# A change to a kernel

A Trainium2 kernel in raw Bass. Each change is traced through the code before it is run; then its result is given, and at the end why.

## The inputs

From the reference program:

~~~python
D_MODEL = 1024
BATCH = 1
SEQ = 1024
DEPTH = 2
N_A = max(1, DEPTH // 2)
N_B = DEPTH - N_A
D_CONV = D_MODEL
CONV_K = 3
N_HEADS = 16
HEAD_DIM = D_MODEL // N_HEADS
D_ATTN = N_HEADS * HEAD_DIM
Q_BLOCK = 128
EPS = 1e-6
DEPTH_2 = 1
HEAD_DIM_2 = 64
SWA_HEADS = 8
SWA_KV_HEADS = 2
SWA_GROUP = SWA_HEADS // SWA_KV_HEADS
WINDOW = 128
DIFF_HEADS = 4
DIFF_VDIM = 2 * HEAD_DIM_2
BLOCK = 128
D_FF = 2816
CONV_WIDTH = 3
RMS_EPS = 1e-6
NEG_INF = -1e30
SWA_Q = SWA_HEADS * HEAD_DIM_2
SWA_KV = SWA_KV_HEADS * HEAD_DIM_2
DIFF_QK = DIFF_HEADS * 2 * HEAD_DIM_2
DIFF_V = DIFF_HEADS * DIFF_VDIM
IN_COLS = SWA_Q + 2 * SWA_KV + 2 * DIFF_QK + DIFF_V + 2 * D_MODEL
_drawn_inputs = setup_inputs
def setup_inputs(seed=0):
    out = dict(first_inputs(seed))
    for name, value in second_inputs(seed + 1).items():
        if name != "x":
            out[name + "_2"] = value
    return out
def setup_inputs(seed=0):
    import zlib
    import numpy as np
    out = dict(_drawn_inputs(seed))
    spreads = {}
    factors = {'a_mod_b': 3.803,
     'a_norm_g': 3.612,
     'kv_mod_b': 8.0,
     'kv_norm_g': 8.0,
     'b_mod_b': 8.0,
     'b_norm_g': 8.0,
     'final_norm_g': 2.803,
     'norm1_g_2': 8.0,
     'swa_sinks_2': 200.0,
     'diff_subln_g_2': 45.981,
     'norm2_g_2': 8.0,
     'conv_b_2': 25.121,
     'final_g_2': 22.742}
    for name, (base, spread) in spreads.items():
        noise = np.random.default_rng([zlib.crc32(name.encode()), seed]).standard_normal(out[name].shape)
        drawn = base * np.exp(spread * noise) if base else spread * noise
        out[name] = __import__('jax').numpy.asarray(drawn.astype(out[name].dtype))
    for name, factor in factors.items():
        out[name] = (out[name] * factor).astype(out[name].dtype)
    return out
~~~

## The kernel

This version passes the check below. Parts that the changes do not touch are left out, as marked.

~~~python
from contextlib import ExitStack
import numpy as np
import concourse.bass as bass
from concourse import mybir
F32 = mybir.dt.float32
F32R = mybir.dt.float32r
ALU = mybir.AluOpType
ACT = mybir.ActivationFunctionType
AX_X = mybir.AxisListType.X
P = 128
T = 1024
D = 1024
KC = D // P
HALF = T // 2
# ... lines 15 to 64 left out
U_KV = U_AOUT + 2 * KC
U_QZ = U_KV + 2 * KC
# ... lines 67 to 96 left out
P1, P2, P6, P5, P7, P4, P3 = range(7)
# ... lines 98 to 128 left out
SWA_STEPS = 2 * SWA_HEADS
# ... lines 130 to 185 left out
        before = [used[b] for b in takes if used[b] is not None]
# ... lines 187 to 193 left out
def program(nc, a, out, known):
    names = {}
    ctx = ExitStack()
    with ctx:
# ... lines 198 to 200 left out
        KIB = 1024
        AT_X, AT_A, AT_B = base, base + 32 * KIB, base + 96 * KIB
        AT_W = base + 160 * KIB
        AT_M = AT_W + 24 * KIB
        AT_C = AT_M + 20 * KIB
        def at(name, offset, shape, dt=F32):
            return nc.alloc_sbuf_tensor_at(name, [P] + shape, dt, offset=offset)
        X = at("X", AT_X, [KC, T])
        opA = at("opA", AT_A, [2, KC, T], F32R)
# ... lines 210 to 218 left out
        small = at("small", AT_C + 2560, [100])
# ... lines 220 to 230 left out
        hn = at("hn", AT_M + 8 * KIB, [2, HALF])
# ... lines 232 to 309 left out
        def hn_of(n, x):
            if n in ("n1", "n2"):
                hf, j = divmod(x, KC)
                return opBf[:, 0, j, HALF:T] if hf else opBf[:, j // QK, j % QK, 0:HALF]
            return hn[:, x % 2, :]
# ... lines 315 to 379 left out
        pe_done, act_done, dve_done, pool_done = sem("pe_done"), sem("act_done"), sem("dve_done"), sem("pool_done")
# ... lines 381 to 406 left out
        def now(s):
            return total.get(id(s), 0)
        def step(s, *name, by=1):
# ... lines 410 to 415 stand in the diff
            return dve_done if u in SPLIT_BY_DVE else pool_done
        def reader(u):
# ... lines 418 to 421 left out
            on_act = (range(U_KV + KC, U_QZ), range(U_QZ + KC, U_BOUT), range(U_IN2 + 13, U_BRANCH))
# ... lines 423 to 434 left out
        LAMS, SUBG, NSINK, MX, RS, RI, QS = 37, 38, 39, 47, 63, 79, 95
# ... lines 436 to 448 left out
        def second_loads(sp):
# ... lines 450 to 455 left out
            def diff_keys(q):
                j, m = diff_map(q)
                slot = key_slot(q)
                if q == 1:
                    sp.wait_ge(pe_done, at("seven", U_IN2, LAST_IN2, P3))
# ... lines 461 to 468 left out
            def swa_keys_values(g):
                if g:
                    sp.wait_ge(pe_done, at("seven", U_IN2, LAST_IN2, P3))
# ... lines 472 to 506 left out
            sp.wait_ge(pe_done, at("seven", U_IN2, LAST_IN2, P7))
            sp.wait_ge(dve_done, at("seven_w", U_IN2, LAST_IN2, P3))
# ... lines 509 to 515 left out
            sp.wait_ge(pe_done, at("seven", U_IN2, LAST_IN2, P3))
# ... lines 517 to 577 left out
        def stick_pe(pe):
            def scores(n):
# ... lines 580 to 587 left out
                for k0 in range(0, (i + 1) * P, HALF):
# ... lines 589 to 591 left out
                    last = k0 + width == (i + 1) * P
# ... lines 593 to 790 left out
        def stick_act(act):
            for n in range(STICK_ITEMS + OUT_LAG + 1):
# ... lines 793 to 805 left out
                if 0 <= m < STICK_ITEMS:
                    for p in range(stick_item(m)[1] // NQ + 1):
# ... lines 808 to 814 left out
                        act.activation(dst, src, ACT.Copy).then_inc(act_done, 1)
                        step(act_done, "stick_hi", c)
        def second_act(act):
            act.preload_act_table_set("natural_log_exp_and_others")
            def exps(x):
                n, hf = divmod(x, 2)
                act.wait_ge(dve_done, at("sec_p", x, 0))
                for b in range(NQ):
                    c = x % 4 * 4 + b
                    p = prob[x % PROBS][:, b * 2 * P:(b + 1) * 2 * P]
                    act.activation(p, p, ACT.Exp, bias=small[:, MX + c:MX + c + 1], scale=-2.0 ** -(n + 1),
                                   accum_out=small[:, RS + c:RS + c + 1]).then_inc(act_done, 1)
                    step(act_done, "sec_e", x, 0)
                c = x % 4 * 4
                act.activation(small[:, RI + c:RI + c + 4], small[:, MX + c:MX + c + 4],
                               ACT.Exp, bias=small[:, SINK + n:SINK + n + 1]).then_inc(act_done, 1)
                step(act_done, "sec_e", x, 0)
            def rows_exp(x):
# ... lines 833 to 835 left out
                for m in (1, 0):
# ... lines 837 to 839 left out
                    act.activation(p, p, ACT.Exp, bias=small[:, MX + c:MX + c + 1], scale=-1.0,
                                   accum_out=small[:, RS + c:RS + c + 1]).then_inc(act_done, 1)
                    step(act_done, "sec_e", x, m)
            def copies(x):
                for p in range(second_pieces(x)):
# ... lines 845 to 849 left out
                    act.activation(copy_slot(x, p), PS[:, turn_bank(c), 0:piece_width(x, p)], ACT.Copy).then_inc(act_done, 1)
                    step(act_done, "sec_aT", x, p)
            def swa_high(x):
# ... lines 853 to 855 left out
                act.activation(opA[:, 0, j, hf * HALF:(hf + 1) * HALF], PS[:, 6 + hf, :], ACT.Copy).then_inc(act_done, 1)
                step(act_done, "swa_hi", j, hf)
            def square(h):
                x = items_of(h)[-1]
                act.wait_ge(pe_done, at("sec_pv", x, second_pieces(x) - 1))
                if h == LAST_HALF:
                    act.wait_ge(dve_done, at("sec_n", STEPS - PAIRS))
                elif h:
                    act.wait_ge(dve_done, at("sec_o", h - 1))
                act.activation(half_tile(h)[:, 0, :], PS[:, 6 + h % 2, :], ACT.Square).then_inc(act_done, 1)
                step(act_done, "sec_sq", h)
# ... lines 867 to 876 left out
            def diff_high(h):
                j, hf = divmod(h, 2)
                act.wait_ge(dve_done, at("sec_o", h))
                act.activation(opA[:, 0, 4 + j, hf * HALF:(hf + 1) * HALF], half_tile(h)[:, 1, :], ACT.Copy).then_inc(act_done, 1)
# ... lines 881 to 924 left out
        def second_dve(dve):
            def swa_probs(x):
                n, hf = divmod(x, 2)
                m = small[:, MX + x % 4 * 4:MX + x % 4 * 4 + 4]
# ... lines 929 to 932 left out
                else:
                    dve.wait_ge(pool_done, at("seven_sum", U_IN2, LAST_IN2, P3))
                    for row in range(2):
                        dve.wait_ge(act_done, at("in2_used", in2_unit(LAST_IN2, row)))
                for b in range(NQ):
                    k = slice(b * 2 * P, (b + 1) * 2 * P)
                    dve.tensor_tensor_reduce(out=prob[x % PROBS][:, k], in0=bias[:, hf, k],
                                             in1=banks(2 * (x % 2))[:, k], scale=1.0,
# ... lines 941 to 946 stand in the diff
            def diff_probs(x):
# ... lines 948 to 954 left out
                for m in (1, 0):
# ... lines 956 to 972 left out
                    dve.tensor_tensor_reduce(out=pair[(x - SWA_STEPS) % PAIRS][m][:, 0:w], in0=bias[:, 0, T - w:],
                                             in1=PS[:].rearrange("p b t -> p (b t)")[:, bank * HALF:bank * HALF + w],
                                             scale=1.0, scalar=-MASKED * 1e3, op0=ALU.add, op1=ALU.min,
                                             accum_out=small[:, c:c + 1]).then_inc(dve_done, 1)
# ... lines 977 to 993 stand in the diff
                    step(dve_done, "sec_n", x)
            def combine_reciprocal(x):
                c = x % 4 * 4
                dve.wait_ge(act_done, at("sec_e", x, 0))
                dve.reciprocal(small[:, RI + c + 1:RI + c + 2], small[:, RS + c + 1:RS + c + 2]).then_inc(dve_done, 1)
                step(dve_done, "sec_r", x)
            def combine(x):
                c, w = x % 4 * 4, (diff_item(x)[1] + 1) * P
                r, f = small[:, RI + c + 1:RI + c + 2], small[:, RI + c:RI + c + 1]
                p0, p1 = (pair[(x - SWA_STEPS) % PAIRS][m][:, 0:w] for m in range(2))
                dve.wait_ge(dve_done, at("sec_r", x))
                dve.scalar_tensor_tensor(out=f, in0=r, scalar=small[:, LAMS:LAMS + 1], in1=small[:, RS + c:RS + c + 1],
# ... lines 1006 to 1008 left out
                dve.scalar_tensor_tensor(out=p0, in0=p1, scalar=f, in1=p0, op0=ALU.mult, op1=ALU.add).then_inc(dve_done, 1)
                step(dve_done, "sec_n", x)
            def swa_low(x):
# ... lines 1012 to 1014 left out
                dve.tensor_tensor(opA[:, 1, j, t], PS[:, 6 + hf, :], opA[:, 0, j, t].bitcast(F32),
# ... lines 1016 to 1044 left out
        def _(sp):
# ... lines 1046 to 1073 left out
            sp.dma_start(small[:, SINK:SINK + 8], a["swa_sinks_2"].to_broadcast([P, 8])).then_inc(vec_in[1], 16)
# ... lines 1075 to 1077 left out
            def mod_loads(pieces):
                for n in pieces:
# ... lines 1080 to 1088 left out
                    if n == EARLY_PIECES:
                        sp.wait_ge(pe_done, at("v_T", U_QZ - 1))
# ... lines 1091 to 1118 left out
            def reload_half_spilled(q, j):
                for hf in range(2):
                    sp.wait_ge(x_half[hf], at("x_half", q, hf))
                if q == U_FFN:
                    sp.wait_ge(pe_done, at("seven", q, SEVENS[q] - 1, P3))
# ... lines 1124 to 1255 left out
        def _(pool):
# ... lines 1257 to 1277 left out
            def split(u):
                s = u % 2
                chunks = UNITS[u][3]
                raw, hi, lo = w_raw[:, s, 0:chunks], w_hi[:, s, 0:chunks], w_lo[:, s, 0:chunks]
                if u in OPENING:
                    raw, hi, lo = blocks(u)
# ... lines 1284 to 1289 left out
                if u in APART:
                    raw, hi, lo = blocks(u)
# ... lines 1292 to 1303 left out
                pool.tensor_copy(hi, raw).then_inc(pool_done, 1)
                step(pool_done)
                pool.wait_ge(pool_done, now(pool_done))
                pool.tensor_tensor(lo, raw, hi.bitcast(F32), ALU.subtract).then_inc(pool_done, 1)
                step(pool_done, "split", u)
            def stick_consts():
                pool.wait_ge(x_out, at("x_out", 0))
                pool.wait_ge(pe_done, at("v_T", U_QZ - 1))
# ... lines 1312 to 1334 left out
            def stick_pool():
                def finish(j, hf):
# ... lines 1337 to 1340 left out
                    pool.tensor_copy(opA[:, 0, j, t], s_o[:, hf, :]).then_inc(pool_done, 1)
# ... lines 1342 to 1358 left out
            def second_pool():
                far = -MASKED * 512
                for hf in range(2):
                    w = bias[:, hf, :].rearrange("p (b k) -> p b k", b=NQ)
                    pool.wait_ge(pe_done, at("seven", U_IN2, LAST_IN2 - 1, P7))
# ... lines 1364 to 1379 left out
                for g in range(2):
                    if g:
                        pool.wait_ge(pe_done, at("seven", U_IN2, LAST_IN2, P3))
                    else:
                        pool.wait_ge(pe_done, at("seven", U_IN2, LAST_IN2, P5))
                        pool.wait_ge(dve_done, at("seven_w", U_IN2, LAST_IN2, P3))
# ... lines 1386 to 1400 left out
                def own_scale(x):
# ... lines 1402 to 1404 left out
                    pool.wait_ge(act_done, at("sec_e", x, 0))
# ... lines 1406 to 1408 left out
                def square_eps(h):
# ... lines 1410 to 1412 left out
                    pool.tensor_tensor(squares_of, squares_of,
                                       diff_diag[:, NQ * (h % 2):NQ * (h % 2) + NQ, :], ALU.add).then_inc(pool_done, 1)
                    step(pool_done, "sec_sq_eps", h)
                def low(h):
# ... lines 1417 to 1420 left out
                    pool.tensor_tensor(opA[:, 1, 4 + j, t], half_tile(h)[:, 1, :], opA[:, 0, 4 + j, t].bitcast(F32),
# ... lines 1422 to 1443 left out
            def weight_sums(q, i):
                a11, a12, a21, a22 = (seven_raw(i, r, k) for r in range(2) for k in range(2))
                for which, in0, in1, op in ((P5, a21, a22, ALU.add), (P6, seven_sum(P5), a11, ALU.subtract),
                                            (P7, a11, a21, ALU.subtract), (P3, a12, seven_sum(P6), ALU.subtract)):
                    pool.wait_ge(seven_in[i % 2], at("seven_in", q, i))
                    if i:
                        pool.wait_ge(dve_done, at("seven_w", q, i - 1, which))
# ... lines 1451 to 1457 stand in the diff
                if u == U_BOUT:
# ... lines 1459 to 1470 left out
        def _(pe):
# ... lines 1472 to 1483 left out
            def unit(u, op_in, ready=None, turned=None, norms=()):
# ... lines 1485 to 1490 left out
                if u == APART[2]:
                    pe.wait_ge(act_done, at("v_hi", U_QZ - 1))
# ... lines 1493 to 1598 left out
            def down(hf, g, n):
# ... lines 1600 to 1604 left out
                if hf == 1 and g == 0:
                    pe.wait_ge(dve_done, at("x_new", "fin2", n - 2, 1) if n >= 2 else at("x_new", "fin2", n * 2 + 5, 0))
# ... lines 1607 to 1626 left out
            def column_sums(hf):
                pe.wait_ge(dve_done, at("sq_add", "fin2", KC - 1, hf))
# ... lines 1629 to 1633 left out
            def turn_row(tb):
                pe.wait_ge(dve_done, at("x_new", "fin2", KC - 1, tb // NQ))
# ... lines 1636 to 1721 left out
            for n in range(KC):
# ... lines 1723 to 1728 left out
                for hf in range(2):
                    rhs = lambda part, k: opA[:, part, k, hf * HALF:(hf + 1) * HALF]
# ... lines 1731 to 1735 left out
            quad(U_FFN, opA, "n2", ("n2",))
# ... lines 1737 to 1754 left out
        def _(act):
            def act_norm(n, hf):
# ... lines 1757 to 1763 stand in the diff
                    act.wait_ge(act_done, now(act_done))
                    act.activation(M[3][:, t], M[3][:, t], ACT.Exp, scale=-0.5).then_inc(act_done, 1)
# ... lines 1766 to 1772 stand in the diff
                    act.wait_ge(act_done, now(act_done))
                    act.activation(M[1][:, t], M[1][:, t], ACT.Exp, scale=-0.5).then_inc(act_done, 1)
                    step(act_done, "rstd", n, hf)
            def act_v(u, x):
# ... lines 1777 to 1780 left out
                if u < U_IN2:
# ... lines 1782 to 1788 stand in the diff
            def act_v_hi(u, x):
# ... lines 1790 to 1796 stand in the diff
                act.wait_ge(act_done, at("v_hi", u))
                act.dma_start(dst, vplain[:, u % 2, 0, :]).then_inc(v_stored[u % 2], 16)
                step(v_stored[u % 2], "v_stored", u, by=16)
            def act_hn(n, x, shift):
# ... lines 1801 to 1819 stand in the diff
                if u in ASIDE:
                    act.wait_ge(pe_done, at("unit", QUADS[u - ASIDE[u]] + KC - 1, 0))
                elif u - 2 in ASIDE:
# ... lines 1823 to 1829 stand in the diff
                act.preload_act_table_set("natural_log_exp_and_others")
                for i in range(2 * KC):
# ... lines 1832 to 1834 left out
                    square(norms[0], j, hf)
                    if i == KC:
# ... lines 1837 to 1850 stand in the diff
                        x = hf * KC + j
                        if x == 4 and n != "b":
                            act_norm(n, 1)
                        if x == 3 and n == "b":
                            act_v(U_QZ - 1, KC - 1)
                        if x == 11 and n == "b":
# ... lines 1857 to 1863 stand in the diff
                if n != "a":
                    act.wait_ge(dve_done, at("x_new", n, j, hf))
                if j >= 2 and n == "a":
                    act.wait_ge(pe_done, at("square_sum", KC * hf + j - 2))
                elif j >= 2:
# ... lines 1869 to 1882 stand in the diff
            act.wait_ge(act_done, now(act_done))
            act.activation(small[:, SILU_C:SILU_C + 16], cols[:, 0:16], ACT.Silu).then_inc(act_done, 1)
            step(act_done, "silu_c")
            for n in range(2 * KC):
                hf, j = divmod(n, KC)
                act.wait_ge(pe_done, at("x_T", n))
                act.wait_ge(act_done, now(act_done))
                act.activation(X[:, j, hf * HALF:(hf + 1) * HALF], PS[:, n % 4, :], ACT.Copy).then_inc(act_done, 1)
                step(act_done, "x_set", n)
                square("a", j, hf)
            act.preload_act_table_set("natural_log_exp_and_others")
            act_norm("a", 0)
            act_parts("a", A_SHIFT)
            act.wait_ge(dve_done, at("lam_sum"))
            act.wait_ge(act_done, now(act_done))
            act.activation(small[:, LAM + 2:LAM + 4], small[:, LAM:LAM + 2], ACT.Exp).then_inc(act_done, 1)
            step(act_done, "lam_exp")
            for j in range(KC):
                u = U_AIN + 4 * j
                for hf in range(2):
# ... lines 1903 to 1905 left out
                    act.wait_ge(act_done, at("hi", "a", 15))
                    act.wait_ge(dve_done, at("lo", "a", 15))
                    act.wait_ge(act_done, now(act_done))
                    act.activation(cs[:, hf, :], PS[:, bank(u, hf), :], ACT.Copy).then_inc(act_done, 1)
# ... lines 1910 to 1918 left out
                for hf in range(2):
                    act.wait_ge(dve_done, at("yz", j, hf))
                    act.wait_ge(act_done, now(act_done))
                    act.activation(opB[:, 0, j, hf * HALF:(hf + 1) * HALF], yt[:, hf, :], ACT.Copy).then_inc(act_done, 1)
                    step(act_done, "yh", j, hf)
            act_half_stage("kv", U_KV, KV_SHIFT, ("kv",))
            def weight_high(q, i, which):
# ... lines 1926 to 1935 left out
                else:
                    act.wait_ge(x_half[which == P3], at("x_half", q, int(which == P3)))
                    act.wait_ge(dve_done, at("xn", NORM_OF[q], 2 * KC - 1))
                if (q, i, which) == (U_IN2, LAST_IN2, P7):
                    act.wait_ge(dve_done, at("seven_w", q, i, P5))
                    act.wait_ge(pool_done, at("seven_sum", q, i, P3))
                act.activation(seven_weight(q, i, which, 0), seven_source(i, which), ACT.Copy).then_inc(act_done, 1)
                step(act_done, "seven_hi", q, i, which)
            def token_high(q, which, c):
# ... lines 1945 to 1947 left out
                act.activation(token_part(which, 0, c), token_sum(which, c), ACT.Copy).then_inc(act_done, 1)
                step(act_done, "token_hi", q, which, c)
            def snap(q, i, n):
                act.wait_ge(pe_done, at("seven", q, i, (P1, P6, P7)[n]))
# ... lines 1952 to 1965 left out
                act.activation(block_tile(q, i, 1)[:, 0:HALF] if n == 2 else M[1][:, n * HALF:(n + 1) * HALF],
                               PS[:, seven_bank(i, P1), :], ACT.Copy).then_inc(act_done, 1)
                step(act_done, "snap", q, i, n)
            def in2_copy(i, row):
                u = in2_unit(i, row)
                act.wait_ge(pe_done, at("unit", u, 1))
                act.wait_ge(dve_done, at("lo", "n1", 2 * KC - 1))
                act.activation(block_tile(U_IN2, i, row)[:], banks(bank(u, 0)), ACT.Copy).then_inc(act_done, 1)
                step(act_done, "in2_copy", u)
            def in2_use(i, row):
# ... lines 1976 to 1986 left out
                if kind == "value":
                    act.wait_ge(pe_done, at("v_T", u))
                    first = seven_bank(i, P1) + 2 * row
                    act.activation(in2_plain(row), PS[:, first:first + 2, :], ACT.Copy).then_inc(act_done, 1)
# ... lines 1991 to 1994 left out
                else:
                    act.activation(in2_stage(row, 0), halves_of(tile[:]), ACT.Copy, scale=in2_scale(in2_place(u))).then_inc(act_done, 1)
# ... lines 1997 to 2014 left out
            def in2_act():
# ... lines 2016 to 2051 left out
                weight_high(q, 1, P7)
# ... lines 2053 to 2055 left out
                for i in range(1, SEVENS[q]):
# ... lines 2057 to 2059 left out
                    weight_high(q, i, P3)
# ... lines 2061 to 2074 left out
                    weight_high(q, i + 1, P7)
# ... lines 2076 to 2078 left out
                    in2_store(SEVENS[q] - 1, row)
            def act_hl(u, former, scale):
# ... lines 2081 to 2087 stand in the diff
                act.wait_ge(dve_done, at("hl_lo", u))
                act.wait_ge(act_done, at("hl_hi", u))
# ... lines 2090 to 2106 left out
            act_stores([U_QZ + n for n in range(KC)], [(q_dram, n * P) for n in range(KC)], [QSCALE] * KC,
                       (U_KV + KC - 2, U_KV + KC - 1))
            for n in range(KC):
                u = U_QZ + KC + n
# ... lines 2111 to 2122 left out
            for n in range(KC):
                for hf in range(2):
                    act.wait_ge(dve_done, at("mz", n, hf))
                    act.wait_ge(act_done, now(act_done))
                    act.activation(opB[:, 0, n, hf * HALF:(hf + 1) * HALF], d_o[:, hf, :], ACT.Copy).then_inc(act_done, 1)
                    step(act_done, "mh", n, hf)
            act_half_stage("n2", U_FFN, SHIFT2, ("n2",))
            def first_copies(f, u):
                for hf in range(2):
                    act.wait_ge(pe_done, at("unit", u, 1))
                    act.wait_ge(dve_done, at("fconv", f - 1, 1) if f else at("lo", "n2", 15))
                    act.activation(M[0][:, hf * HALF:(hf + 1) * HALF], PS[:, bank(u, hf), :], ACT.Copy).then_inc(act_done, 1)
# ... lines 2135 to 2140 left out
            def z_high(f, hf):
# ... lines 2142 to 2146 left out
                act.activation(z_part(f, 0, hf), yt[:, hf, :], ACT.Copy).then_inc(act_done, 1)
# ... lines 2148 to 2236 left out
            def column_rstd(hf):
                r = small[:, RS + NQ * hf:RS + NQ * hf + NQ]
                act.wait_ge(pe_done, at("norm_sum", "fin2", hf))
                act.wait_ge(act_done, now(act_done))
                act.activation(r, PS[:, 2 * hf, 0:NQ], ACT.Ln, bias=small[:, EPS_COL:EPS_COL + 1],
# ... lines 2242 to 2245 left out
                step(act_done, "rstd", "fin2", hf)
            act.preload_act_table_set("natural_log_exp_and_others")
            for n in range(KC):
                square("fin2", n, 0)
            square("fin2", 0, 1)
            column_rstd(0)
            for n in range(1, KC):
                square("fin2", n, 1)
            column_rstd(1)
        @block.vector
        def _(dve):
            def mod_steps(pieces):
                for n in pieces:
# ... lines 2259 to 2262 left out
                    c = small[:, src:src + 1]
                    dve.wait_ge(mod_in[n % 2], at("mod_in", n))
# ... lines 2265 to 2275 stand in the diff
            def mod_unit(u):
                if u - 1 in MOD_SUM_IN:
# ... lines 2278 to 2280 left out
            def mod_out(g):
# ... lines 2282 to 2286 left out
                dve.tensor_tensor(mod[:, g, :], sums, cols[:, b:b + KC], ALU.add).then_inc(dve_done, 1)
                step(dve_done, "mod_out", g)
            def gains(gname, scale):
                g = cols[:, C[gname]:C[gname] + KC]
                dve.wait_ge(dve_done, now(dve_done))
                dve.scalar_tensor_tensor(out=small[:, GS:GS + KC], in0=mod[:, scale, :], scalar=1.0, in1=g,
                                         op0=ALU.add, op1=ALU.mult).then_inc(dve_done, 1)
                step(dve_done, "gains", gname)
            def sq_add(n, j, hf):
                t = slice(hf * HALF, (hf + 1) * HALF)
                slot = M[4][:, t] if n == "n1" else (M[0] if j % 2 == 0 else M[2])[:, t] if n == "a" else sq_slot(n, j)
# ... lines 2298 to 2316 stand in the diff
                dve.tensor_tensor(M[3][:, t], M[3][:, t], PS[:, 6 + hf, :], ALU.mult).then_inc(dve_done, 1)
                step(dve_done, "mean_n1", hf)
# ... lines 2319 to 2325 stand in the diff
                r = M[3] if n == "n1" else M[1]
                hf, j = divmod(x, KC)
                t = slice(hf * HALF, (hf + 1) * HALF)
                if not (n == "n1" or j):
                    dve.wait_ge(act_done, at("rstd", "kv" if n == "b" else n, hf))
                if n == "a" and x == 0:
# ... lines 2332 to 2345 stand in the diff
                names[("h_" + n, j, hf)] = names[("lo", n, x)]
            def parts(n, gname, scale, u_last, ready=0):
                gains(gname, scale)
                for x in range(2 * KC + 1):
                    if ready <= x < 2 * KC:
                        xn_part(n, x, None if u_last is None else (u_last, u_last))
                    if x:
                        lo_part(n, x - 1)
# ... lines 2354 to 2360 stand in the diff
                u0 = QUADS[q]
                def adds(j, hf):
                    for m in norms:
                        sq_add(m, j, hf)
                for i in range(2 * KC):
# ... lines 2366 to 2373 left out
                    if i == KC:
                        gains(gname, scale)
                        if n == "n1":
                            c = C["final_norm_g"]
                            dve.wait_ge(dve_done, now(dve_done))
                            dve.tensor_tensor(small[:, GS:GS + KC], small[:, GS:GS + KC], cols[:, c:c + KC], ALU.mult).then_inc(dve_done, 1)
                            step(dve_done)
                            mean_n1(0)
                    if n == "n1" and i == KC + 1:
                        rstd_n1(0)
                    if KC + 1 < i < 2 * KC:
                        lo_part(n, j - 2)
                    if KC < i < 2 * KC - 1:
                        xn_part(n, j - 1, dead)
                adds(KC - 1, 1)
                xn_part(n, KC - 2, dead)
                xn_part(n, KC - 1, dead)
                dve_split(q + 3)
                lo_part(n, KC - 2)
                lo_part(n, KC - 1)
                if n == "n1":
                    mean_n1(1)
                    rstd_n1(1)
                for x in range(KC, 2 * KC + 1):
                    if x < 2 * KC:
                        xn_part(n, x, dead)
                    if x > KC:
                        lo_part(n, x - 1)
# ... lines 2402 to 2408 left out
            def first_steps(g, ks):
                for kc in ks:
                    src = SILU_C + 8 * MODS[g][2] + kc
                    c = small[:, src:src + 1]
# ... lines 2413 to 2419 left out
                    else:
                        dve.wait_ge(dve_done, now(dve_done))
                        dve.scalar_tensor_tensor(out=acc[:], in0=first_mods[g][:, kc, :], scalar=c,
                                                 in1=acc[:], op0=ALU.mult, op1=ALU.add).then_inc(dve_done, 1)
# ... lines 2424 to 2433 left out
            dve.reduce_sum(small[:, LAM:LAM + 2], lam_rows[:, 512:640].rearrange("p (i d) -> p i d", i=2), AX_X).then_inc(dve_done, 1)
# ... lines 2435 to 2455 left out
            dve.tensor_scalar(small[:, NSINK:NSINK + 8], small[:, SINK:SINK + 8], -1.0, None, ALU.mult).then_inc(dve_done, 1)
# ... lines 2457 to 2462 left out
            def conv(src, w, j, kc, hf, bias_col, name):
# ... lines 2464 to 2471 left out
                else:
                    dve.wait_ge(dve_done, now(dve_done))
                    dve.tensor_scalar(o, src[:, t0:t0 + HALF], w_of(2), b, ALU.mult, ALU.add).then_inc(dve_done, 1)
                    step(dve_done)
                for tap, back in ((1, 1), (0, 2)):
                    lo = max(0, back - t0)
                    dve.wait_ge(dve_done, now(dve_done))
                    dve.scalar_tensor_tensor(out=o[:, lo:], in0=src[:, t0 + lo - back:t0 + HALF - back],
                                             scalar=w_of(tap), in1=o[:, lo:], op0=ALU.mult, op1=ALU.add).then_inc(dve_done, 1)
# ... lines 2481 to 2520 left out
            def residual(n, u, gate, j, hf, back=None):
                t = slice(hf * HALF, (hf + 1) * HALF)
                at_bank = down_bank(hf, j) if n == "fin2" else bank(u, hf)
# ... lines 2524 to 2530 stand in the diff
                step(dve_done, "x_new", n, j, hf)
                names[("free", u)] = names[("x_new", n, j, hf)]
# ... lines 2533 to 2539 stand in the diff
                step(dve_done, "hl_lo", u)
# ... lines 2541 to 2548 left out
            for n in range(KC):
                mod_unit(U_QZ + n)
                hl_lo(U_QZ + n, QSCALE)
            for n in range(KC, 2 * KC + 1):
                mod_unit(U_QZ + n)
            stick_dve(dve)
            half_stage("n1", U_IN2, B_GATE, 0, ("fin1", "n1"), "norm1_g_2", SCALE1, (U_BOUT + KC - 1, U_BOUT + 2 * KC - 1))
# ... lines 2556 to 2567 left out
            def token_sums(q, c0):
                for which, last in ((P5, None), (P7, P5), (P6, P7), (P4, P6)):
                    for c in (c0, c0 + 1):
# ... lines 2571 to 2576 left out
                        else:
                            dve.wait_ge(dve_done, at("token_sum", q, last, c))
                        dve.tensor_tensor(out_of, in0, in1, ALU.subtract).then_inc(dve_done, 1)
                        step(dve_done, "token_sum", q, which, c)
            def block_sum(q, i, row, hf):
# ... lines 2582 to 2600 left out
                dve.tensor_tensor(tile[:, hf * HALF:(hf + 1) * HALF], former, PS[:, seven_bank(i, which), :],
                                  ALU.add).then_inc(dve_done, 1)
# ... lines 2603 to 2611 left out
            def in2_dve():
# ... lines 2613 to 2622 left out
                for which in (P6, P5, P7, P4):
# ... lines 2624 to 2633 left out
                for i in range(SEVENS[q]):
                    if i:
                        weight_low(q, i + 1, P1)
                        weight_low(q, i, P3)
# ... lines 2638 to 2644 left out
                    weight_low(q, i + 1, P7)
# ... lines 2646 to 2648 left out
            def scale_x(n, gname, j, hf):
                t = slice(hf * HALF, (hf + 1) * HALF)
# ... lines 2651 to 2657 stand in the diff
            dve.wait_ge(pool_done, at("q_scales"))
            in2_dve()
            second_dve(dve)
            dve.wait_ge(gates_in, at("gates_in"))
            for n in range(KC):
# ... lines 2663 to 2666 left out
                for hf in range(2):
                    t = slice(hf * HALF, (hf + 1) * HALF)
# ... lines 2669 to 2691 stand in the diff
                    names[("h_merged", n, hf)] = names[("merged", n, hf)]
                if n < KC - 1:
# ... lines 2694 to 2709 left out
            def tap(f, hf, back):
# ... lines 2711 to 2717 left out
                dve.scalar_tensor_tensor(out=yt[:, hf, lo:], in0=M[0][:, t0 + lo - back:t0 + HALF - back],
                                         scalar=cols[:, w:w + 1], in1=yt[:, hf, lo:], op0=ALU.mult,
                                         op1=ALU.add).then_inc(dve_done, 1)
# ... lines 2721 to 2792 left out
            def row_out(tb):
                c = RS + tb
                row = M[ROW_PLACES[tb % 4]]
                dve.wait_ge(act_done, at("rstd", "fin2", tb // NQ))
# ... lines 2797 to 2832 left out
~~~

## The check

Each version is built for the chip and then run in the instruction-level simulator with its race detector on. The run must end, and the outputs must be finite and agree with the reference within bounds. A version can fail by a data race, a semaphore race, a deadlock, NaN or inf, wrong values, a read of memory that it has not written, or a refusal by the build. The simulator fills memory that was never written with NaN and refuses most reads of bytes that still belong to an earlier tile. The race detector takes semaphore waits and drains, with what follows from them, as order. Queue order serves between TensorE's matmuls and transposes, except in the row-tile case below; on another engine it does not order a compute instruction's write after an earlier compute instruction's read, whatever the distance. It also counts as data races, when nothing orders them, two engines on one PSUM bank and 32-partition quadrant, reads included; two matmuls from different row tiles of one tiling mode into one bank and quadrant; and two Pool instructions in which different Q7 cores both read or both write the same 16 partitions, the cores being counted from each operand's start partition. A wait on an engine's compute instruction covers its earlier compute instructions. Most reads of SBUF or PSUM bytes last written under another tensor's name are refused, padding included.

## Change 1, to the kernel above

~~~diff
--- before.py
+++ after.py
@@ -410,6 +410,8 @@
             total[id(s)] = now(s) + by
             if name:
                 names[name] = now(s)
+        def older(s, n):
+            return now(s) - n
         def at(*name):
             return known.get(name, 0)
         def split_by(u):
@@ -941,6 +943,10 @@
                                              scalar=-MASKED * 1e3, op0=ALU.add, op1=ALU.min,
                                              accum_out=m[:, b:b + 1]).then_inc(dve_done, 1)
                     step(dve_done)
+                    if x and b == 1:
+                        swa_total(x - 1)
+                    if x and b == 2:
+                        swa_reciprocal(x - 1)
                 dve.wait_ge(dve_done, now(dve_done))
                 dve.tensor_scalar(m, m, 2.0 ** -(n + 1), small[:, NSINK + n:NSINK + n + 1], ALU.mult, ALU.min).then_inc(dve_done, 1)
                 step(dve_done, "sec_p", x, 0)
@@ -977,17 +983,26 @@
                     step(dve_done, "sec_p", x, m)
                     if m and x - 1 >= SWA_STEPS:
                         combine_reciprocal(x - 1)
+            def swa_total(x):
+                c = x % 4 * 4
+                r = small[:, RI + c:RI + c + 4]
+                dve.wait_ge(act_done, at("sec_e", x, 0))
+                dve.wait_ge(dve_done, older(dve_done, 1))
+                dve.tensor_tensor(r, r, small[:, RS + c:RS + c + 4], ALU.add).then_inc(dve_done, 1)
+                step(dve_done, "swa_total", x)
+            def swa_reciprocal(x):
+                c = x % 4 * 4
+                r = small[:, RI + c:RI + c + 4]
+                dve.wait_ge(dve_done, at("swa_total", x))
+                dve.reciprocal(r, r).then_inc(dve_done, 1)
+                step(dve_done, "swa_r", x)
             def swa_norm(x):
                 c = x % 4 * 4
                 r = small[:, RI + c:RI + c + 4]
-                dve.wait_ge(act_done, at("sec_e", x, 0))
-                dve.wait_ge(dve_done, now(dve_done))
-                dve.tensor_tensor(r, r, small[:, RS + c:RS + c + 4], ALU.add).then_inc(dve_done, 1)
-                step(dve_done)
-                dve.wait_ge(dve_done, now(dve_done))
-                dve.reciprocal(r, r).then_inc(dve_done, 1)
-                step(dve_done)
-                dve.wait_ge(dve_done, now(dve_done))
+                if x == SWA_STEPS - 1:
+                    swa_total(x)
+                    swa_reciprocal(x)
+                dve.wait_ge(dve_done, at("swa_r", x))
                 for b in range(NQ):
                     p = prob[x % PROBS][:, b * 2 * P:(b + 1) * 2 * P]
                     dve.tensor_scalar(p, p, r[:, b:b + 1], None, ALU.mult).then_inc(dve_done, 1)
@@ -1451,7 +1466,7 @@
                     else:
                         pool.wait_ge(x_half[1], at("x_half", q, 1))
                         pool.wait_ge(dve_done, at("xn", NORM_OF[q], 2 * KC - 1))
-                    pool.wait_ge(pool_done, now(pool_done))
+                    pool.wait_ge(pool_done, older(pool_done, 1) if which in (P7, P3) else now(pool_done))
                     pool.tensor_tensor(seven_sum(which), in0, in1, op).then_inc(pool_done, 1)
                     step(pool_done, "seven_sum", q, i, which)
             for u in range(len(UNITS)):
@@ -1757,7 +1772,7 @@
                 t = slice(hf * HALF, (hf + 1) * HALF)
                 if n == "n1":
                     act.wait_ge(dve_done, at("mean_n1", hf))
-                    act.wait_ge(act_done, now(act_done))
+                    act.wait_ge(act_done, older(act_done, 1))
                     act.activation(M[3][:, t], M[3][:, t], ACT.Ln, bias=small[:, EPS_COL:EPS_COL + 1],
                                    scale=1.0 / D).then_inc(act_done, 1)
                     step(act_done)
@@ -1766,7 +1781,7 @@
                     step(act_done, "rstd2", hf)
                 else:
                     act.wait_ge(pe_done, at("norm_sum", n, hf))
-                    act.wait_ge(act_done, now(act_done))
+                    act.wait_ge(act_done, older(act_done, 1))
                     act.activation(M[1][:, t], PS[:, 4 + hf, :], ACT.Ln, bias=small[:, EPS_COL:EPS_COL + 1],
                                    scale=1.0 / D).then_inc(act_done, 1)
                     step(act_done)
@@ -1782,7 +1797,7 @@
                     act.wait_ge(dve_done, at("mod_step", EARLY_PIECES - 1))
                 else:
                     act.wait_ge(dve_done, at("sq_add", "n1", KC - 1, 1))
-                act.wait_ge(act_done, now(act_done))
+                act.wait_ge(act_done, older(act_done, 1))
                 act.activation(vt[:], banks(bank(u, 0)), ACT.Copy).then_inc(act_done, 1)
                 step(act_done, "vt", u)
                 names[("free", u)] = names[("vt", u)]
@@ -1790,7 +1805,7 @@
                 act.wait_ge(pe_done, at("v_T", u))
                 if x >= 2:
                     act.wait_ge(v_stored[(u - 2) % 2], at("v_stored", u - 2))
-                act.wait_ge(act_done, now(act_done))
+                act.wait_ge(act_done, older(act_done, 1))
                 act.activation(vplain[:, u % 2, 0, :], banks(4), ACT.Copy).then_inc(act_done, 1)
                 step(act_done, "v_hi", u)
             def store_v(u, x, dst):
@@ -1801,19 +1816,22 @@
                 hf, j = divmod(x, KC)
                 s = x % 2
                 act.wait_ge(dve_done, at("gains", "a_norm_g") if n == "a" and x < 2 else at("xn", n, x))
-                act.wait_ge(act_done, now(act_done))
+                act.wait_ge(act_done, older(act_done, 1))
                 act.activation(hn_of(n, x), xn[:, s, :], ACT.Identity, bias=mod[:, shift, j:j + 1],
                                scale=small[:, GS + j:GS + j + 1]).then_inc(act_done, 1)
                 step(act_done, "hn", n, x)
-            def act_part(n, x, shift):
+            def act_hi(n, x):
                 hf, j = divmod(x, KC)
+                if n == "b" and j == 0:
+                    act.wait_ge(pe_done, at("unit", U_QZ - 1, hf))
+                act.wait_ge(act_done, at("hn", n, x))
+                act.activation(opA[:, 0, j, hf * HALF:(hf + 1) * HALF], hn_of(n, x), ACT.Copy).then_inc(act_done, 1)
+                step(act_done, "hi", n, x)
+            def act_part(n, x, shift, last):
                 if (n, x) != ("b", 0):
                     act_hn(n, x, shift)
-                if n == "b" and j == 0:
-                    act.wait_ge(pe_done, at("unit", U_QZ - 1, hf))
-                act.wait_ge(act_done, now(act_done))
-                act.activation(opA[:, 0, j, hf * HALF:(hf + 1) * HALF], hn_of(n, x), ACT.Copy).then_inc(act_done, 1)
-                step(act_done, "hi", n, x)
+                if x and x - 1 >= last:
+                    act_hi(n, x - 1)
             def act_split(u):
                 raw, hi, _ = blocks(u)
                 act.wait_ge(w_in[u % 2], at("w_in", u))
@@ -1823,7 +1841,6 @@
                     act.wait_ge(pe_done, at("unit", u - 4, 1))
                 else:
                     act.wait_ge(pe_done, at("unit", u - 2, 1))
-                act.wait_ge(act_done, now(act_done))
                 act.activation(hi, raw, ACT.Copy).then_inc(act_done, 1)
                 step(act_done, "w_hi", u)
             def act_half_stage(n, q, shift, norms):
@@ -1837,14 +1854,16 @@
                         for m in norms:
                             act_norm(m, 0)
                     if KC < i < 2 * KC - 1:
-                        act_part(n, j - 1, shift)
+                        act_part(n, j - 1, shift, 0)
                 act_split(q + 3)
-                act_part(n, KC - 2, shift)
-                act_part(n, KC - 1, shift)
+                act_part(n, KC - 2, shift, 0)
+                act_part(n, KC - 1, shift, 0)
+                act_hi(n, KC - 1)
                 for m in norms:
                     act_norm(m, 1)
                 for x in range(KC, 2 * KC):
-                    act_part(n, x, shift)
+                    act_part(n, x, shift, KC)
+                act_hi(n, 2 * KC - 1)
             def act_parts(n, shift):
                 for hf in range(2):
                     for j in range(KC):
@@ -1857,7 +1876,8 @@
                             act_v_hi(U_QZ - 1, KC - 1)
                         if x == 12 and n == "b":
                             store_v(U_QZ - 1, KC - 1, v_dram[KC - 1])
-                        act_part(n, x, shift)
+                        act_part(n, x, shift, 0)
+                act_hi(n, 2 * KC - 1)
             def square(n, j, hf):
                 t = slice(hf * HALF, (hf + 1) * HALF)
                 slot = (M[0] if j % 2 == 0 else M[2])[:, t] if n == "a" else sq_slot(n, j)
@@ -1869,14 +1889,14 @@
                     act.wait_ge(dve_done, at("sq_add", n, j - 2, hf))
                 elif hf and n != "a":
                     act.wait_ge(dve_done, at("sq_add", n, KC - 2 + j, 0))
-                act.wait_ge(act_done, now(act_done))
+                act.wait_ge(act_done, older(act_done, 1))
                 act.activation(slot, X[:, j, t], ACT.Square).then_inc(act_done, 1)
                 step(act_done, "sq", n, j, hf)
                 if n == "fin1":
                     c = C["final_norm_g"] + j
                     if j:
                         act.wait_ge(dve_done, at("sq_add", "n1", j - 1, hf))
-                    act.wait_ge(act_done, now(act_done))
+                    act.wait_ge(act_done, older(act_done, 1))
                     act.activation(M[4][:, t], X[:, j, t], ACT.Square, scale=cols[:, c:c + 1]).then_inc(act_done, 1)
                     step(act_done, "sq", "n1", j, hf)
             act.wait_ge(dve_done, at("cols"))
@@ -2081,7 +2101,6 @@
                 act.wait_ge(pe_done, at("unit", u, 1))
                 if former is not None:
                     act.wait_ge(stored[former % 2], at("stored", former))
-                act.wait_ge(act_done, now(act_done))
                 act.activation(stage[:, u % 2, 0, :], banks(bank(u, 0)), ACT.Copy, scale=scale).then_inc(act_done, 1)
                 step(act_done, "hl_hi", u)
             def store_hl(u, dram, row0):
@@ -2265,11 +2284,11 @@
                     if n % MOD_PIECES == 0:
                         dve.wait_ge(pe_done, at("mod_sum", g - 1))
                     if kc == 0:
-                        dve.wait_ge(dve_done, now(dve_done))
+                        dve.wait_ge(dve_done, older(dve_done, 1))
                         dve.tensor_scalar(acc, mod_raw[:, n % 2, :], c, None, ALU.mult).then_inc(dve_done, 1)
                         step(dve_done, "mod_step", n)
                     else:
-                        dve.wait_ge(dve_done, now(dve_done))
+                        dve.wait_ge(dve_done, older(dve_done, 1))
                         dve.scalar_tensor_tensor(out=acc, in0=mod_raw[:, n % 2, :], scalar=c, in1=acc,
                                                  op0=ALU.mult, op1=ALU.add).then_inc(dve_done, 1)
                         step(dve_done, "mod_step", n)
@@ -2298,19 +2317,19 @@
                 total = M[3] if n == "n1" else M[1]
                 if j == 0:
                     dve.wait_ge(act_done, at("sq", n, j, hf))
-                    dve.wait_ge(dve_done, now(dve_done))
+                    dve.wait_ge(dve_done, older(dve_done, 1))
                     dve.tensor_copy(total[:, t], slot).then_inc(dve_done, 1)
                     step(dve_done, "sq_add", n, j, hf)
                 else:
                     dve.wait_ge(act_done, at("sq", n, j, hf))
-                    dve.wait_ge(dve_done, now(dve_done))
+                    dve.wait_ge(dve_done, older(dve_done, 1))
                     dve.tensor_tensor(total[:, t], total[:, t], slot, ALU.add).then_inc(dve_done, 1)
                     step(dve_done, "sq_add", n, j, hf)
             def mean_n1(hf):
                 t = slice(hf * HALF, (hf + 1) * HALF)
                 dve.wait_ge(act_done, at("rstd", "fin1", hf))
                 dve.wait_ge(pe_done, at("norm_sum", "n1", hf))
-                dve.wait_ge(dve_done, now(dve_done))
+                dve.wait_ge(dve_done, older(dve_done, 1))
                 dve.tensor_tensor(M[3][:, t], M[1][:, t], M[1][:, t], ALU.mult).then_inc(dve_done, 1)
                 step(dve_done)
                 dve.wait_ge(dve_done, now(dve_done))
@@ -2319,7 +2338,7 @@
             def rstd_n1(hf):
                 t = slice(hf * HALF, (hf + 1) * HALF)
                 dve.wait_ge(act_done, at("rstd2", hf))
-                dve.wait_ge(dve_done, now(dve_done))
+                dve.wait_ge(dve_done, older(dve_done, 1))
                 dve.tensor_tensor(M[3][:, t], M[3][:, t], M[1][:, t], ALU.mult).then_inc(dve_done, 1)
                 step(dve_done)
             def xn_part(n, x, dead):
@@ -2332,14 +2351,13 @@
                     dve.wait_ge(pe_done, at("norm_sum", "a", 1))
                 if dead is not None and j == 0:
                     dve.wait_ge(pe_done, at("unit", dead[hf], hf))
-                dve.wait_ge(dve_done, now(dve_done))
+                dve.wait_ge(dve_done, now(dve_done) if n == "n1" and j == 0 else older(dve_done, 1))
                 dve.tensor_tensor(xn[:, x % 2, :], X[:, j, t], r[:, t], ALU.mult).then_inc(dve_done, 1)
                 step(dve_done, "xn", n, x)
             def lo_part(n, x):
                 hf, j = divmod(x, KC)
                 t = slice(hf * HALF, (hf + 1) * HALF)
                 dve.wait_ge(act_done, at("hi", n, x))
-                dve.wait_ge(dve_done, now(dve_done))
                 dve.tensor_tensor(opA[:, 1, j, t], hn_of(n, x), opA[:, 0, j, t].bitcast(F32),
                                   ALU.subtract).then_inc(dve_done, 1)
                 step(dve_done, "lo", n, x)
@@ -2354,7 +2372,6 @@
             def dve_split(u):
                 raw, hi, lo = blocks(u)
                 dve.wait_ge(act_done, at("w_hi", u))
-                dve.wait_ge(dve_done, now(dve_done))
                 dve.tensor_tensor(lo, raw, hi.bitcast(F32), ALU.subtract).then_inc(dve_done, 1)
                 step(dve_done, "split", u)
             def half_stage(n, q, gate, back, norms, gname, scale, dead):
@@ -2524,7 +2541,7 @@
                 dve.wait_ge(pe_done, at("unit", u, hf))
                 if back is not None:
                     dve.wait_ge(x_back[j], at("x_back", back, j))
-                dve.wait_ge(dve_done, now(dve_done))
+                dve.wait_ge(dve_done, older(dve_done, 1))
                 dve.scalar_tensor_tensor(out=X[:, j, t], in0=PS[:, at_bank, :],
                                          scalar=mod[:, gate, j:j + 1], in1=X[:, j, t], op0=ALU.mult,
                                          op1=ALU.add).then_inc(dve_done, 1)
@@ -2533,7 +2550,6 @@
             half_stage("kv", U_KV, A_GATE, None, ("kv",), "kv_norm_g", KV_SCALE, (U_AOUT - 1, U_AOUT - 1))
             def hl_lo(u, scale):
                 dve.wait_ge(act_done, at("hl_hi", u))
-                dve.wait_ge(dve_done, now(dve_done))
                 dve.scalar_tensor_tensor(out=stage[:, u % 2, 1, :], in0=banks(bank(u, 0)),
                                          scalar=scale, in1=stage[:, u % 2, 0, :].bitcast(F32), op0=ALU.mult,
                                          op1=ALU.subtract).then_inc(dve_done, 1)
@@ -2651,7 +2667,7 @@
                 c = C[gname] + j
                 dve.wait_ge(rstd_in, at("rstd_in"))
                 dve.wait_ge(x_back[j], at("x_back", 1, j))
-                dve.wait_ge(dve_done, now(dve_done))
+                dve.wait_ge(dve_done, older(dve_done, 1))
                 dve.scalar_tensor_tensor(out=X[:, j, t], in0=X[:, j, t], scalar=cols[:, c:c + 1],
                                          in1=M[1][:, t], op0=ALU.mult, op1=ALU.mult).then_inc(dve_done, 1)
                 step(dve_done, "x_" + n, j, hf)
@@ -2669,23 +2685,23 @@
                     dve.wait_ge(pe_done, at("unit", u, 1))
                     if n:
                         dve.wait_ge(act_done, at("mh", n - 1, hf))
-                    dve.wait_ge(dve_done, now(dve_done))
+                    dve.wait_ge(dve_done, older(dve_done, 1))
                     dve.tensor_tensor(d_o[:, hf, :], gates[:, n, t], PS[:, 2 * s + hf, :], ALU.mult).then_inc(dve_done, 1)
                     step(dve_done)
                     dve.wait_ge(pe_done, at("sec_pv", STEPS - 1, second_pieces(STEPS - 1) - 1))
-                    dve.wait_ge(dve_done, now(dve_done))
+                    dve.wait_ge(dve_done, older(dve_done, 1))
                     dve.tensor_tensor(M[4 - 1][:, t], gates[:, KC + n, t], PS[:, 4 + 2 * s + hf, :], ALU.mult).then_inc(dve_done, 1)
                     step(dve_done)
                 names[("free", u)] = now(dve_done)
                 for hf in range(2):
                     t = slice(hf * HALF, (hf + 1) * HALF)
-                    dve.wait_ge(dve_done, now(dve_done))
+                    dve.wait_ge(dve_done, older(dve_done, 1))
                     dve.tensor_tensor(d_o[:, hf, :], d_o[:, hf, :], M[3][:, t], ALU.add).then_inc(dve_done, 1)
                     step(dve_done, "mz", n, hf)
                 for hf in range(2):
                     t = slice(hf * HALF, (hf + 1) * HALF)
                     dve.wait_ge(act_done, at("mh", n, hf))
-                    dve.wait_ge(dve_done, now(dve_done))
+                    dve.wait_ge(dve_done, older(dve_done, 1))
                     dve.tensor_tensor(opB[:, 1, n, t], d_o[:, hf, :], opB[:, 0, n, t].bitcast(F32),
                                       ALU.subtract).then_inc(dve_done, 1)
                     step(dve_done, "merged", n, hf)
~~~

### Trace

1. Hunks in diff order.
- `older(s, n)` returns `now(s) - n`.
- `swa_probs` calls `swa_total(x - 1)` after b = 1 and `swa_reciprocal(x - 1)` after b = 2. `swa_norm` keeps them only for x = 15. Columns RI, RS and MX of `small` are touched.
- Pool `weight_sums`: P7 and P3 wait one instruction less (`seven_sum`).
- ACT `act_norm` (M[3], M[1]), `act_v` (`vt`), `act_v_hi` (`vplain`), `act_hn` (`hn`, `opBf`): wait loosened by one.
- `act_part` is split. `act_hi(n, x - 1)` now follows `act_hn(n, x)`, with tail calls, and writes `opA[:, 0]`.
- `act_split` and `hl_hi` lose their own-engine wait.
- `square`: both waits loosened (reads X; writes M[0]/M[2], `sq_slot`, M[4]).
- DVE `mod_steps`, `sq_add`, `mean_n1`, `rstd_n1`, `xn_part`, `residual`, `scale_x` and the merge are loosened. `lo_part`, `dve_split` and `hl_lo` lose the wait.

2. SWA reciprocal. At x = 1, `swa_total(0)` waits `sec_e, 0, 0`, which covers ACT's writes of RI and RS 0..3. The preceding DVE instruction writes MX+5 and `prob[1 % PROBS]`, so nothing overlaps. The reciprocal waits on `swa_total`, and the norm waits on `swa_r`. Since x = 15 has no later `swa_probs`, `swa_norm` issues the pair itself. In a middle trip, x = 9, the total for 8 uses columns 0..3 while `m` is MX+4..7. The final `tensor_scalar(m, ...)` still waits for everything. The call site of `swa_norm` is left out; the printed values are ordered by their named waits.

3. Pool sums. P7 reads a11 and a21, not the result of P6 in flight. P3 reads `seven_sum(P6)`, two instructions back, and waiting for all but the last (P7) covers it. Whether the sums share slots is in left-out lines.

4. `act_norm`. For "a", hf 0, Ln writes M[1][:, 0:512] after `norm_sum`. The previous ACT instruction is a square into M[0]/M[2], which does not touch M[1]. The Exp after it keeps `now`. For n1, the mean chain through DVE orders M[3].

5. `square("a", j, hf)`. Its caller prints, with nothing between:
`act.activation(X[:, j, hf * HALF:(hf + 1) * HALF], PS[:, n % 4, :], ACT.Copy).then_inc(act_done, 1)`, `step(act_done, "x_set", n)`, `square("a", j, hf)`.
Let the `x_set` of n = 0 bring `act_done` to V. Inside `square`, `n != "a"` is false, so no DVE wait is made. With j = 0 the `square_sum` wait is skipped, and `elif hf and n != "a"` is false too. What remains is `act.wait_ge(act_done, older(act_done, 1))`, a wait for V-1.
The activation then reads `X[:, 0, 0:512]`, the bytes the immediately preceding ACT instruction is writing.

6. Can another wait close it? At n = 5 (hf 0, j = 5) the PE wait is `square_sum` 3, which concerns an older square and not `x_set` 5. At n = 15 (hf 1, j = 7) it is `square_sum` 13. None implies `x_set` n. The removed count was exactly this edge.
Does ACT's FIFO serve? The Trainium skill's VectorE page reports that the per-instruction drain does not make a same-engine read-after-write safe, and it includes a ScalarE accumulator result read stale by the next op. The race check takes waits and drains as order, and queue order is granted only to TensorE. So all 16 trips hold an unordered write and read of X.

7. The other side of `square("a")`: slot M[0]/M[2] alternates, and the PE wait covers the reader for j >= 2. For j = 0 of hf 1, `t` is the other half, so the bytes differ. For fin1 and kv the X bytes come from DVE's residual, and the wait on `x_new` closes those; the M[4] square reads the same X, written by DVE.

8. `act_hn`/`act_hi` slots. The order is hn(x-1), hi(x-2), hn(x). The loosened wait leaves out hi(x-2), which reads slot x % 2. In `parts`, DVE issues lo(x-2) before xn(x), and lo(x-2) waited on hi(x-2). ACT's wait on `xn, n, x` therefore carries that order.

9. Does the delay of `act_hi` hang the half stage? DVE at i = 9 issues xn(0). At i = 10 (j = 2), `lo_part(n, j - 2)` comes before `xn_part(n, j - 1)`, so lo(0) waits on `hi, n, 0`, and xn(1) stands behind it.
ACT at i = 9 runs `act_part(n, 0, ...)`: hn(0) only, since `if x and ...` is false. At i = 10, hn(1) first waits on `xn, n, 1`, and only afterwards does `act_hi(n, 0)` issue. DVE waits for hi(0), ACT for xn(1). That is a cycle. It first occurs in the "kv" half stage. The "a" and "b" stages use `parts`, where xn(1) precedes lo(0), and they are free of it.

10. Remaining DVE places.
- `xn_part` after `rstd_n1` keeps `now` for j = 0 of n1, which covers M[3].
- Merge: the order is d_o hf 0, M[3] hf 0, d_o hf 1, M[3] hf 1. The add at hf 0 needs the first two, and the add at hf 1 needs M[3] hf 1, which is one before the last. Both are covered.
- `hl_lo`, `dve_split` and `lo_part` read ACT results named in their waits.
- `mod_steps` with kc > 0 reads `acc`, which an earlier step wrote. Which `acc` each piece uses is left out, so it stays undecided.
- `sq_add` back to back would need the previous total; some of its call lines are left out as well.

11. Weighing. Two faults follow from printed lines. The unordered read of X in `square("a")` is met while X is first set, at n = 0 on every run. The cycle between hi(0) and xn(1) stands later, in the kv half stage. Both are certain; the race is met first in execution. A data race on X between ACT's copy and ACT's Square is the forecast. Deadlock is the next candidate, should the cycle be looked for before the run.

Verdict before the run: it fails with a data race (chance of passing: 2 in 100).

### Result

The version failed with a data race.

~~~text
RaceCondition: Single-core race (core 0)
READ(X_49) without proper synchronization with prior op WRITE(X_49) which is Activation instruction #2, but this READ is only synchronized with Activation instructions through #1.
Prior Instruction I-17573 : ACT Activation wait:S[act_done]>=1 out=[dt.float32@X_49_set:[[8192, 128], [1, 512]]] in=[dt.float32@PS_set:[[4096, 128], [1, 512]], 0, 1, 0] func=ActivationFunctionType.Copy  update:S[act_done]++1
Current Instruction I-17575 : ACT Activation wait:S[act_done]>=1 out=[dt.float32@M0_55_set:[[1024, 128], [1, 512]]] in=[dt.float32@X_49_set:[[8192, 128], [1, 512]], 0, 1, 0] func=ActivationFunctionType.Square  update:S[act_done]++1
~~~

## Trying a fix

Step 5: I-17575, the first Square, waits `act_done` >= 1 although I-17573, instruction #2, writes X_49. Square "a" needs the full count. Step 9's cycle also needs each first-half `act_hi` before the next `act_hn`; the running totals of step 10 may need their previous step, so both get a wait for it by name.

~~~diff
--- before.py
+++ after.py
@@ -1855,8 +1855,9 @@
                             act_norm(m, 0)
                     if KC < i < 2 * KC - 1:
-                        act_part(n, j - 1, shift, 0)
+                        act_part(n, j - 1, shift, KC)
+                        act_hi(n, j - 1)
                 act_split(q + 3)
-                act_part(n, KC - 2, shift, 0)
-                act_part(n, KC - 1, shift, 0)
+                act_part(n, KC - 2, shift, KC)
+                act_part(n, KC - 1, shift, KC - 2)
                 act_hi(n, KC - 1)
                 for m in norms:
@@ -1890,5 +1891,5 @@
                 elif hf and n != "a":
                     act.wait_ge(dve_done, at("sq_add", n, KC - 2 + j, 0))
-                act.wait_ge(act_done, older(act_done, 1))
+                act.wait_ge(act_done, now(act_done) if n == "a" else older(act_done, 1))
                 act.activation(slot, X[:, j, t], ACT.Square).then_inc(act_done, 1)
                 step(act_done, "sq", n, j, hf)
@@ -2289,5 +2290,5 @@
                         step(dve_done, "mod_step", n)
                     else:
-                        dve.wait_ge(dve_done, older(dve_done, 1))
+                        dve.wait_ge(dve_done, max(older(dve_done, 1), at("mod_step", n - 1)))
                         dve.scalar_tensor_tensor(out=acc, in0=mod_raw[:, n % 2, :], scalar=c, in1=acc,
                                                  op0=ALU.mult, op1=ALU.add).then_inc(dve_done, 1)
@@ -2323,5 +2324,5 @@
                 else:
                     dve.wait_ge(act_done, at("sq", n, j, hf))
-                    dve.wait_ge(dve_done, older(dve_done, 1))
+                    dve.wait_ge(dve_done, max(older(dve_done, 1), at("sq_add", n, j - 1, hf)))
                     dve.tensor_tensor(total[:, t], total[:, t], slot, ALU.add).then_inc(dve_done, 1)
                     step(dve_done, "sq_add", n, j, hf)
~~~

Square "a" now waits for the copy of its X half. In the half stages hi(0) to hi(5) stand before the next wait on xn, so DVE's lo can proceed; hi(6) may follow hn(7), as DVE issues xn(7) before lo(6). Both running sums wait for their last total. The main risk left is an alias in left-out lines, such as blocks or `sq_slot` over bytes that ACT or DVE touched one instruction earlier. Chance of passing: 70 in 100.

The patched version passed the check.

The run confirms the repair as a whole; no hunk was tested alone, and the patched version was not run on a chip. The patch cures the race. "each first-half `act_hi` before the next `act_hn`" is false: the patch leaves hi(6) after hn(7). The delay is given up for hi(0) to hi(5), the loosened wait for "a" squares. The added `mod_step` and `sq_add` waits rest on guesses at left-out lines.

## Why change 1 failed

The deciding rule is the check's: on ACT only waits and drains order a write before a later read. Before the change, `now(act_done)` in `square` closed the pair.

A chip can be harmed: the Trainium skill's VectorE page reports stale same-engine reads measured without a semaphore. No run here put this pair of ACT instructions on a chip, so harm here is likely, not shown.

The trace in hindsight. The forecast was right, and steps 5 and 6 decided it.

Step 9's cycle also holds on recount from the printed order. The failing run stopped before it, so no run showed it. The patched version does not have it: `act_hi(n, j - 1)` now directly follows `act_part(n, j - 1, shift, KC)`, and hi(6) can wait behind hn(7) because `xn_part(n, KC - 1, dead)` precedes `lo_part(n, KC - 2)`.

Left-out lines limited step 2 (call of `swa_norm`), step 3 (sum slots) and step 10 (`acc`, `sq_add` calls); the failing run's message settles none of these. The patched version passed with added waits at both places of step 10, so its pass does not show whether the looser waits there were faults.

To carry over. When a same-engine wait is loosened by one instruction, list the immediate predecessor at each call site and check that it neither writes what the instruction reads or writes nor reads what it writes, unless another wait orders the two. When one engine's step is delayed behind its next item, check that the other engine does not wait for that step before it produces the item.
